# A change to a kernel

A Trainium2 kernel in raw Bass. Each change is traced through the code before it is run; then its result is given, and at the end why.

## The inputs

From the reference program:

~~~python
D_MODEL = 2048
BATCH = 1
SEQ = 128
DEPTH = 1
DEC_BATCH = 1
DEC_SEQ = 128
PAST_LEN = 128
GRID_W = 64
NORM_EPS = 1e-6
M_HEADS = 4
M_QK = 128
M_V = 256
M_CHUNK = 64
M_QK_W = M_HEADS * M_QK
M_V_W = M_HEADS * M_V
M_GATES = 4 * M_HEADS
A_HEADS = 16
A_KV = 4
A_GROUP = A_HEADS // A_KV
A_HD = 64
A_Q_W = A_HEADS * A_HD
A_KV_W = A_KV * A_HD
WINDOW = 128
ROPE_THETA = 10000.0
D_FF = 5632
N_MOD = 9
IN_SIZES = (M_QK_W, M_QK_W, M_V_W, M_V_W, M_GATES, A_Q_W, A_KV_W, A_KV_W, D_MODEL, D_MODEL)
IN_COLS = 2 * M_QK_W + 2 * M_V_W + M_GATES + A_Q_W + 2 * A_KV_W + 2 * D_MODEL
kernel_name = 'hybrid_mlstm_swa_flow_step'
~~~

The reference program's inputs, by name, type and shape:

~~~text
x_prompt: float32 [1, 128, 2048]
x_sample: float32 [1, 128, 2048]
cache_attn_k: float32 [1, 1, 128, 4, 64]
cache_attn_v: float32 [1, 1, 128, 4, 64]
state_mlstm_C: float32 [1, 1, 2, 4, 256, 128]
state_mlstm_n: float32 [1, 1, 2, 4, 128]
state_mlstm_m: float32 [1, 1, 2, 4]
c: float32 [1, 2048]
c_ctx: float32 [2048]
ada_w: float32 [1, 2048, 18432]
ada_b: float32 [1, 18432]
norm_ffn1_w: float32 [1, 2048]
ffn1_wi: float32 [1, 2048, 11264]
ffn1_wo: float32 [1, 5632, 2048]
norm_mix_w: float32 [1, 2048]
w_in: float32 [1, 2048, 8720]
mlstm_gate_b: float32 [1, 16]
mlstm_norm_w: float32 [1, 1024]
attn_q_norm_w: float32 [1, 64]
attn_k_norm_w: float32 [1, 64]
attn_sink: float32 [1, 16]
w_proj_m: float32 [1, 1024, 2048]
w_proj_a: float32 [1, 1024, 2048]
w_out: float32 [1, 2048, 2048]
norm_ffn2_w: float32 [1, 2048]
ffn2_wi: float32 [1, 2048, 11264]
ffn2_wo: float32 [1, 5632, 2048]
~~~

## The kernel

This version passes the check below. Parts that the changes do not touch are left out, as marked.

~~~python
from contextlib import ExitStack
import numpy as np
import concourse.bass as bass
from concourse import mybir
F32 = mybir.dt.float32
F32R = mybir.dt.float32r
ALU = mybir.AluOpType
ACT = mybir.ActivationFunctionType
AX = mybir.AxisListType
P = 128
D = 2048
KD = D // P
GROUPS = 2
CTX, LAT = 0, 1
TOK = GROUPS * P
CH = 512
NCH = D // CH
D_FF = 5632
FCH = D_FF // CH
MH, MQK, MV = 4, 128, 256
AH, AKV, HD = 16, 4, 64
NMOD = 9
# ... lines 23 to 34 left out
NG = 4 * MH
# ... lines 36 to 44 left out
AHEAD = 3
PAIRS = ((0, 0), (1, 0), (0, 1), (1, 1), (2, 0), (2, 1), (3, 0), (3, 1))
ADDED = 4 * (FCH - 2) + 1
Z_ORDER = (0, 1, 2, 3, 6, 7, 8, 4, 5)
RAW, SPL = 4, 4
SH1, SC1, G1, SH2, SC2, G2, SH3, SC3, G3 = range(NMOD)
# ... lines 51 to 56 stand in the diff
VEC_Z = (FCH - 2) * VEC
VEC_M = VEC_Z + VEC
VEC_O = VEC_M + 3 * VEC
VEC_F2 = VEC_O + VEC
# ... lines 61 to 73 left out
C_ID, C_SEL, C_TRI, C_MASK, C_COS, C_SIN, C_TWO = 0, 128, 160, 416, 672, 736, 800
C_W = 816
# ... lines 76 to 85 left out
    for half, pos in enumerate((np.arange(P) // GRID_W, np.arange(P) % GRID_W)):
# ... lines 87 to 98 left out
        self.eng, self.sem, self.n = eng, sem, 0
# ... lines 100 to 104 left out
def build(nc, I, O):
    ctx = ExitStack()
    with ctx:
        def sem(name):
            return ctx.enter_context(nc.semaphore(name))
# ... lines 110 to 113 left out
        def place(name, shape, dt=F32, at=None):
            if at is not None:
                top[0] = at
            size = 4 * int(np.prod(shape[1:]))
            t = nc.alloc_sbuf_tensor_at(name, shape, dt, offset=top[0])
            top[0] += (size + 31) // 32 * 32
            assert top[0] <= 229344, (name, top[0])
            return t
        x = place("x", [P, GROUPS, D])
        xT_hi = place("xT_hi", [P, KD, TOK], F32R)
        xT_lo = place("xT_lo", [P, KD, TOK], F32R)
# ... lines 125 to 128 left out
        cst = place("cst", [P, C_W])
        adacols = place("adacols", [P, NMOD * KD, GROUPS])
        ctile = place("ctile", [P, KD, 32])
        normw = place("normw", [P, 3, KD])
# ... lines 133 to 136 left out
        colrows = place("colrows", [80, P])
        diag = place("diag", [P, GROUPS, P], at=ROWS)
        gate_rows = place("gate_rows", [2 * KD, 2, P], at=ROWS)
        SLOT = top[0]
# ... lines 141 to 145 left out
        sg = place("sg", [P, GROUPS, CH])
        hT_hi = place("hT_hi", [P, 4, TOK], F32R)
        hT_lo = place("hT_lo", [P, 4, TOK], F32R)
        xm = place("xm", [P, KD, TOK], at=AFTER_ACC)
        Z = place("Z", [P, GROUPS, ZW], at=SLOT)
        SCR = top[0]
# ... lines 152 to 157 stand in the diff
        gate_bc = place("gate_bc", [P, GROUPS, D], at=SCR + 16384)
        top[0] = AFTER_ADA
        ada_bias = place("ada_bias", [P, 2, CH])
        ada_rows_sb = place("ada_rows_sb", [P, CH])
        AFTER_ROWS = top[0]
        wg_raw = place("wg_raw", [P, KD, NG])
        wg = place("wg", [P, KD, 2, NG], F32R)
# ... lines 165 to 171 left out
        MN = top[0]
        m_normw = place("m_normw", [P, MH * MV])
        biascol1 = place("biascol1", [P, 4 * (VCH2 - VCH1)], at=MN)
# ... lines 175 to 197 left out
        biascol = place("biascol", [P, 4 * (NMOD * NCH - VCH2)])
# ... lines 199 to 228 left out
        ps = nc.alloc_psum_tensor("ps", [P, 8, CH], F32)
# ... lines 230 to 232 left out
        hi_ready, lo_ready, units_done = sem("hi_ready"), sem("lo_ready"), sem("units_done")
        cst_landed, consts_landed, rows_landed, x_landed = sem("cst_landed"), sem("consts_landed"), sem("rows_landed"), sem("x_landed")
        cols_ps, cond_silu, zeroed = sem("cols_ps"), sem("cond_silu"), sem("zeroed")
        ada_landed, bias_landed = sems("ada_landed", 4), sems("bias_landed", 2)
        ada_x_landed = sems("ada_x_landed", 2)
        one_ready, mac_done, acc_T_done, acc_summed = sem("one_ready"), sem("mac_done"), sem("acc_T_done"), sem("acc_summed")
        ada_m_landed = sems("ada_m_landed", 2)
        ada_used, ada_rows_done = sem("ada_used"), sem("ada_rows_done")
        ada_sel_done, ada_cols_done = sem("ada_sel_done"), sem("ada_cols_done")
# ... lines 242 to 247 stand in the diff
        xn_dve, xn_act = sem("xn_dve"), sem("xn_act")
        norm_ps, xm_ready, xT_hi_ready, xT_lo_ready = sem("norm_ps"), sem("xm_ready"), sem("xT_hi_ready"), sem("xT_lo_ready")
        silu_done, h_done, hT_ps, hT_hi_ready, hT_lo_ready, acc_done = (
            sem("silu_done"), sem("h_done"), sem("hT_ps"), sem("hT_hi_ready"), sem("hT_lo_ready"), sem("acc_done"))
# ... lines 252 to 300 left out
        def _(sp):
            def bias(n):
                c = PRE_CHUNKS[n]
                at_least(sp, ada_rows_done, n - 1)
                src = I["ada_b"][0:1, c * CH:(c + 1) * CH].broadcast_to([GROUPS, CH])
                sp.dma_start(ada_bias[0:GROUPS, n % 2, :], src).then_inc(bias_landed[n % 2], 16)
            def ada_load(n, tiles=range(4)):
                c = PRE_CHUNKS[n]
                if 0 in tiles and n:
                    bias(n)
                for q in tiles:
                    w = I["ada_w"][0].rearrange("(q k p) n -> q p k n", k=4, p=P)[q]
                    if n in (3, 5, 7) and q < 2:
                        at_least(sp, ada_used, 4 * n + q - 7 if n > 3 else 0)
                        sp.dma_start(ada_x[:, q, :, :], w[:, :, c * CH:(c + 1) * CH]).then_inc(ada_x_landed[q], 16)
                    else:
                        at_least(sp, ada_used, 4 * n + q - (7 if n in (4, 6, 8) and q < 2 else 3))
                        sp.dma_start(ada_w_sb[:, q, :, :], w[:, :, c * CH:(c + 1) * CH]).then_inc(ada_landed[q], 16)
            def tile(ts, tx, src):
                at_least(sp, lo_ready, 2 * (ts + tx) - 2 * RAW + 2)
                sp.dma_start(raw_w[:, ts % RAW, :, :], src).then_inc(raw_landed[ts % RAW], 16)
            def rows(w, q):
                return w[0].rearrange("(q k p) n -> q p k n", k=4, p=P)[q]
            def ffn(f, t0):
                wi, wo = I[f"ffn{f + 1}_wi"], I[f"ffn{f + 1}_wo"]
                def ffn_in(i, ts, tx):
                    for part in range(2):
                        for q in range(4):
                            tile(ts + 4 * part + q, tx, rows(wi, q)[:, :, bass.ds(i * CH + part * D_FF, CH)])
                def ffn_out(j, ts, tx):
                    src = wo[0].rearrange("(q k p) n -> p q k n", k=4, p=P)
                    for n in range(NCH):
                        s = src[:, j:j + 1, :, n * CH:(n + 1) * CH] if isinstance(j, int) else \
# ... lines 334 to 351 stand in the diff
                with sp.Fori(2 - f, FCH - 1) as i:
                    ffn_in(i, t0 + 8, (i - 1) * 12)
                    ffn_out(i - 1, t0 + 16, (i - 1) * 12)
                ffn_in(FCH - 1, t0 + 8 + 12 * (FCH - 2), 0)
                src = wo[0].rearrange("(q k p) n -> p q k n", k=4, p=P)
                for m, (n, b) in enumerate(PAIRS):
                    tile(t0 + 16 + 12 * (FCH - 2) + m, 0, src[:, FCH - 2 + b, :, n * CH:(n + 1) * CH])
            ffn(0, U_F1 // 2)
            w_in = I["w_in"]
            for n, c in enumerate(Z_ORDER):
                at = c * CH + (NG if c >= 6 else 0)
# ... lines 363 to 377 left out
            def store(n, g):
                name = ("y_prompt", "y_sample")[g]
                sp.dma_start(O[name][0][:, n * CH:(n + 1) * CH], x[:, g, n * CH:(n + 1) * CH]).then_inc(out_landed, 16)
            for n in range(3):
                sp.wait_ge(x_updated, 2 * NCH + n + 1)
                for g in range(GROUPS):
                    store(n, g)
            sp.wait_ge(x_ctx, 3)
            store(3, CTX)
            sp.wait_ge(x_updated, 3 * NCH)
            store(3, LAT)
            sp.wait_ge(out_landed, 16 * 2 * NCH)
            sp.wait_ge(state_stored, 16 * 5)
            sp.wait_ge(kv_stored, 16 * 2)
        @blk.gpsimd
        def _(pool):
            pool.wait_ge(ada_used, 4 * 8)
            pool.memset(acc[:], 0.0).then_inc(acc_done, 1)
            pool.wait_ge(ada_used, 4 * ADA_PRE + 4)
            def all_rows(ap, n):
                return ap.broadcast_to([P, n])
            pool.dma_start(wg_raw[:], I["w_in"][0].rearrange("(k p) n -> p k n", p=P)[:, :, IN_GATES:IN_GATES + NG]).then_inc(wg_landed, 16)
# ... lines 400 to 411 left out
            for d in range(2):
                pool.dma_start(m0_row[32 * d + MH:32 * d + 2 * MH, :],
                             I["state_mlstm_m"][0, 0, d].rearrange("(h a) -> h a", a=1)).then_inc(misc_landed, 16)
            def gate_load(r):
                for g in range(GROUPS):
                    row = gate_dram[r].rearrange("(a k) g p -> g a k p", a=1)[g]
                    pool.dma_start(gate_bc[:, g, :].rearrange("q (k p) -> q k p", p=P),
                                   row.broadcast_to([P, KD, P])).then_inc(gate_landed, 16)
            def gate_store(r, at):
                pool.dma_start(gate_dram[r].rearrange("k g p -> (k g) p"), gate_rows[:, at, :]).then_inc(gate_stored, 16)
            pool.wait_ge(gate_rows_ready, 1)
            pool.dma_start(cst[:, C_TRI:], I["consts"][:, C_TRI:]).then_inc(consts_landed, 16)
# ... lines 424 to 446 left out
            chain = Chain(pool, pool_chain)
# ... lines 448 to 491 left out
        def _(pe):
            def ada_q(c, q):
                if q == 0:
                    at_least(pe, ada_rows_done, c)
                other = isinstance(c, int) and c in (3, 5, 7) and q < 2
                if other:
                    pe.wait_ge(ada_x_landed[q], 8 * (c - 1))
                else:
                    pe.wait_ge(ada_landed[q], landed(c, q))
                w = ada_x if other else ada_w_sb
                for j in range(4):
                    mm = pe.matmul(ps[32 * j:32 * j + 32, 6, :], ctile[:, 4 * q + j, :],
                                   w[:, q, j, :], start=(q == 0), stop=(q == 3))
                mm.then_inc(ada_used, 1)
            def ada_acc(c):
                for q in range(4):
                    ada_q(c, q)
# ... lines 509 to 523 left out
            def ada_sel(p, c):
                pe.wait_ge(ada_rows_done, p + 1)
                at_least(pe, ada_cols_done, c)
                for b in range(4):
                    mm = pe.matmul(ps[32 * b:32 * b + 32, 7, 0:P], cst[:, C_SEL:C_SEL + 32],
                                   ada_rows_sb[:, b * P:(b + 1) * P], start=True, stop=True)
                mm.then_inc(ada_sel_done, 1)
            def ada_T(c):
                pe.wait_ge(ada_blk_ready, c + 1)
                pe.transpose(ps[:, 7, P:2 * P], ada_rows_sb[:, 0:P], ident).then_inc(ada_T_done, 1)
# ... lines 534 to 548 left out
            def norm0(banks):
                pe.wait_ge(diag_ready, 2)
                for j in banks:
                    for b in range(2):
                        for g in range(GROUPS):
                            k = 2 * j + b
                            mm = pe.matmul(ps[:, j, b * TOK + g * P:b * TOK + (g + 1) * P],
                                           x[:, g, k * P:(k + 1) * P], diag[:, g, :], start=True, stop=True)
                    mm.then_inc(norm_ps, 1)
            def unit(us, ux, hi, lo, kb, banks, first, last, halves=(0, 1), groups=(CTX, LAT)):
                pe.wait_ge(lo_ready, us + ux + 1)
                slot = us % SPL
                for kk in halves:
                    for g in groups:
                        a_hi = hi[:, kb + kk, g * P:(g + 1) * P]
                        a_lo = lo[:, kb + kk, g * P:(g + 1) * P]
                        out = ps[:, banks + g, :]
                        pe.matmul(out, a_hi, w_hi[:, slot, kk, :], start=(first and kk == 0), stop=False)
                        pe.matmul(out, a_hi, w_lo[:, slot, kk, :], start=False, stop=False)
                        mm = pe.matmul(out, a_lo, w_hi[:, slot, kk, :], start=False, stop=(last and kk == 1))
                if 1 in halves and LAT in groups:
                    mm.then_inc(units_done, 1)
                return mm
            def x_chunk(us, ux, banks, between=None, stage=None):
                for k in range(8):
                    if stage is not None:
                        pe.wait_ge(xT_lo_ready, 8 * stage + k + 1)
                        if k == 0:
                            pe.wait_ge(xm_act, 8 * stage + 1)
                    unit(us + k, ux, xT_hi, xT_lo, 2 * k, banks, k == 0, k == 7)
                    if between:
                        between(k)
# ... lines 581 to 585 left out
            def ffn(f, u0, stage):
                def ffn_in(i, us, ux, ada=False):
# ... lines 588 to 593 left out
                    def u_between(k):
                        if ada:
                            if k == 5:
                                ada_quarter(i, 2)
                                ada_quarter(i, 3)
                                pe.wait_ge(ada_cols_done, 2 * i + 5)
                                gate_T((G1,))
                    first = isinstance(i, int) and i == 0
                    if not first:
                        pe.wait_ge(silu_done, FCH * f + i)
# ... lines 604 to 606 left out
                    if not first:
                        pe.wait_ge(h_done, FCH * f + i)
                        pe.wait_ge(acc_done, (ADDED + 4) * f + 4 * i - 3)
                    x_chunk(us + 8, ux, 2, u_between)
                def ffn_out(j, us, ux, between=None, mid=None):
                    for n in range(NCH):
                        banks = 4 if n % 2 == 0 else 2
                        if n == 0:
                            pe.wait_ge(hT_lo_ready, FCH * f + j + 1)
                        elif n == 1:
                            pe.wait_ge(h_done, FCH * f + j + 2)
# ... lines 618 to 625 left out
                def h_transposes(i):
                    pe.wait_ge(h_done, FCH * f + i + 1)
                    if isinstance(i, int) and i == FCH - 1:
                        pe.wait_ge(acc_done, (ADDED + 4) * f + ADDED)
                    elif not isinstance(i, int) or i:
                        pe.wait_ge(acc_done, (ADDED + 4) * f + 4 * i)
                    for b in range(4):
                        for g in range(GROUPS):
                            mm = pe.transpose(ps[:, 4 + b // 2, (b % 2) * TOK + g * P:(b % 2) * TOK + (g + 1) * P],
# ... lines 635 to 686 stand in the diff
                    def g_between(k):
                        if k == 1:
                            h_transposes(0)
                    x_chunk(u0 + 16, 0, 0, g_between)
                    pe.wait_ge(h_done, FCH + 1)
                    x_chunk(u0 + 24, 0, 2)
                    ffn_out(0, u0 + 32, 0)
                    h_transposes(1)
                def last():
# ... lines 696 to 698 left out
                    for m, (n, b) in enumerate(PAIRS[:6]):
                        if m in (0, 2):
                            pe.wait_ge(hT_lo_ready, FCH * f + FCH - 1 + m // 2)
                        if m == 1:
                            pe.wait_ge(h_done, FCH * f + FCH)
# ... lines 704 to 730 left out
                if f == 0:
                    with pe.Fori(2, FCH - 1) as i:
                        def sums():
                            pe.wait_ge(silu_done, i + 1)
# ... lines 735 to 738 left out
                else:
# ... lines 740 to 742 left out
                                vec_T(t + 4 * G3 - 1, vec_acc, t * VEC + VEC_F2, 6)
                        step(2 * t)
                        step(2 * t + 1, between)
                    pe.wait_ge(ada_cols_done, 4 * NMOD)
# ... lines 747 to 764 stand in the diff
            norm0(range(7, 8))
            ffn(0, U_F1, 0)
            norm(1)
            for m in range(2):
                x_chunk(U_IN + 8 * m, 0, 2 * m, None, 1 if m == 0 else None)
            pe.wait_ge(wg_ready, 1)
            for k in range(KD):
                for half, xT in enumerate((xT_hi, xT_lo)):
# ... lines 773 to 791 left out
            def scan_T():
# ... lines 793 to 795 left out
                pe.transpose(ps[:, 4, 40:40 + 2 * MH], n0_rows[:], cst[0:2 * MH, C_ID:C_ID + 2 * MH]).then_inc(mT_ps, 1)
            def m_last():
                pe.wait_ge(m_ready, 1)
                for d in range(2):
                    last = (P - 1, 0)[d]
# ... lines 801 to 1084 left out
        def _(act):
            chain = Chain(act, act_chain)
            def split(us, ux):
                if isinstance(ux, int) and us + ux >= U_END:
                    return
                slot = (us // 2) % RAW
                if us % 2 == 0:
                    act.wait_ge(raw_landed[slot], 16 * (us // 2 // RAW + 1) + ux * 2)
                at_least(act, units_done, us + ux - SPL + 1)
                half = us % 2
                act.copy(w_hi[:, us % SPL, :, :], raw_w[:, slot, 2 * half:2 * half + 2, :]).then_inc(hi_ready, 1)
# ... lines 1096 to 1117 left out
            def sumsq(s, n, g):
# ... lines 1119 to 1122 left out
                act.activation(sg[:, g, :], x[:, g, n * CH:(n + 1) * CH], ACT.Square,
                               accum_out=small[:, 4 * g + n:4 * g + n + 1]).then_inc(sumsq_ready, 1)
            def root_table():
                act.activation(small[:, 60:61], cst[:, C_ID:C_ID + 1], ACT.Sqrt)
            def root(s, g):
                act.wait_ge(var_ready, 2 * s + g + 1)
                act.activation(small[:, 12 + g:13 + g], small[:, 10 + g:11 + g], ACT.Sqrt).then_inc(root_ready, 1)
# ... lines 1130 to 1136 stand in the diff
                act.wait_ge(xn_act, q + 1)
                for b in range(2):
                    for g in range(GROUPS):
                        k = 4 * q + 2 + b
                        ins = act.activation(xm[:, k, g * P:(g + 1) * P], xm[:, k, g * P:(g + 1) * P], ACT.Identity,
                                             scale=acol[:, k, g:g + 1], bias=adacols[:, SH1 * KD + k, g:g + 1])
# ... lines 1143 to 1149 stand in the diff
                    act.wait_ge(norm_ps, norm_done(s, g, j))
                    for b in range(2):
                        k = 2 * j + b
                        ins = act.activation(xm[:, k, g * P:(g + 1) * P], ps[:, j, b * TOK + g * P:b * TOK + (g + 1) * P],
                                             ACT.Identity, scale=acol[:, k, g:g + 1], bias=adacols[:, sh * KD + k, g:g + 1])
                    ins.then_inc(xm_act, 1)
                def hi(j, done):
                    act.wait_ge(xm_act if j % 2 else xm_ready, base + done)
                    act.copy(xT_hi[:, 2 * j:2 * j + 2, :], xm[:, 2 * j:2 * j + 2, :]).then_inc(xT_hi_ready, 1)
# ... lines 1159 to 1181 left out
            def ffn(f, u0):
                def hT_hi_of(i):
                    act.wait_ge(hT_ps, FCH * f + i + 1)
                    act.copy(hT_hi[:].rearrange("p (a b) t -> p a (b t)", a=2), ps[:, 4:6, :]).then_inc(hT_hi_ready, 1)
                def hT2_hi_of_last():
                    act.wait_ge(hT_ps, FCH * (f + 1))
                    act.wait_ge(mac_done, VEC_Z if f == 0 else VEC_F2 + 4 * VEC)
                    act.copy(hT2_hi[:].rearrange("p (a b) t -> p a (b t)", a=2), ps[:, 4:6, :]).then_inc(hT_hi_ready, 1)
                def ffn_in(i, us, ux, ada=False, last=False, g3=None):
                    first = isinstance(i, int) and i == 0
                    for k in range(16):
# ... lines 1193 to 1213 left out
                        if k == 7:
                            act.wait_ge(units_done, us + ux + 8)
                            if not first:
                                act.wait_ge(h_done, FCH * f + i)
                            act.activation(sg[:], ps[:, 0:2, :], ACT.Silu).then_inc(silu_done, 1)
                def step(i, ux, g3=None):
                    ffn_in(i, u0 + 16, ux, f == 0 and (not isinstance(i, int) or i > 1), False, g3)
                    for k in range(8):
                        split(u0 + 32 + k + AHEAD, ux)
                        if f == 0:
                            if k == 5:
                                ada_dve(i + 1, 1)
                def prologue():
                    for q in range(4):
# ... lines 1228 to 1247 stand in the diff
                                ada_tile(VCH1 + 1, q, 2 * q)
                if f == 0:
                    prologue()
                else:
# ... lines 1252 to 1261 left out
                for e in range(13):
# ... lines 1263 to 1265 left out
                    if f == 0 and e == 6:
                        act.wait_ge(h_done, FCH)
# ... lines 1268 to 1272 left out
                if f == 0:
# ... lines 1274 to 1278 left out
                    sumsq(1, 3, CTX)
                    root(1, CTX)
                    split(U_IN + 1, 0)
            act.dma_start(cst[:, 0:C_TRI], I["consts"][:, 0:C_TRI]).then_inc(cst_landed, 16)
            for n, name in enumerate(("c_ctx", "c", "norm_ffn1_w", "norm_mix_w", "norm_ffn2_w")):
# ... lines 1284 to 1296 stand in the diff
            for n in range(NCH):
                for g in range(GROUPS):
                    sumsq(0, n, g)
            for g in range(GROUPS):
                root(0, g)
            def xn_copy(n):
                j = 2 * n + 1
                act.wait_ge(norm_ps, j + 1)
                act.copy(xm[:, 2 * j:2 * j + 2, :].rearrange("p a t -> p (a t)"), ps[:, j, :]).then_inc(xn_act, 1)
# ... lines 1306 to 1310 left out
            act.copy(wg[:, :, 0, :], wg_raw[:]).then_inc(wg_hi_ready, 1)
            def evict(n):
                c, banks = Z_ORDER[n], (0, 2, 0, 2, 6, 6, 6, 4, 6)[n]
                act.wait_ge(units_done, U_IN + 8 * n + 8)
# ... lines 1315 to 1323 left out
            for v in range(32):
# ... lines 1325 to 1328 left out
                if v == 10:
                    act.wait_ge(consts_landed, 16)
                    act.copy(ident_r[:], cst[:, C_ID:C_ID + P])
                    act.copy(mask_r[:].rearrange("p d t -> p (d t)"), cst[:, C_MASK:C_MASK + 2 * P]).then_inc(masks_ready, 1)
                if v == 18:
                    act.wait_ge(absf_ready, 1)
                    chain(act.activation(exp_negm[:], absf[:], ACT.Exp, scale=-1.0))
                    act.activation(den[:], exp_negm[:], ACT.Ln, bias=1.0).then_inc(softplus_ready, 1)
# ... lines 1337 to 1345 left out
            def decays_of(i):
# ... lines 1347 to 1349 left out
                for hd in range(MH):
                    ins = act.activation(decays[:, i % 2, hd, :], ps[:, 4 + i % 2, hd * P:(hd + 1) * P], ACT.Exp,
                                         bias=apad[:, d, g * MH + hd:g * MH + hd + 1], scale=-1.0)
                ins.then_inc(decays_ready, 1)
            def sv_copy(p):
                if p == 0:
                    act.wait_ge(CT_ps, 4)
                for n in range(2 * p, 2 * p + 2):
                    act.wait_ge(sv_ps, n + 1)
                    act.copy(num[:, n, :], ps[:, 2 + n % 2, 0:MV + 1]).then_inc(sv_copied, 1)
            def exps(i):
# ... lines 1361 to 1363 left out
                for c in range(heads):
                    col = 4 * i + c if i < 4 else AH + 2 * (i - 4) + c
# ... lines 1366 to 1488 left out
        def _(dve):
            chain = Chain(dve, dve_chain)
            def split(us, ux):
                if isinstance(ux, int) and us + ux >= U_END:
                    return
                slot, half = (us // 2) % RAW, us % 2
                dve.wait_ge(hi_ready, us + ux + 1)
                dve.tensor_tensor(w_lo[:, us % SPL, :, :], raw_w[:, slot, 2 * half:2 * half + 2, :],
                                  w_hi[:, us % SPL, :, :].bitcast(F32), ALU.subtract).then_inc(lo_ready, 1)
            def ada_rows(c, par, uses):
                dve.wait_ge(ada_used, 4 * c + 4)
                dve.wait_ge(bias_landed[par], uses)
                at_least(dve, ada_T_done, c)
                dve.tensor_tensor(ada_rows_sb[:], ps[:, 6, :], ada_bias[:, par, :], ALU.add).then_inc(ada_rows_done, 1)
# ... lines 1503 to 1506 left out
            def ada_blk(c):
                dve.wait_ge(ada_sel_done, c + 1)
                dve.tensor_copy(ada_rows_sb[:, 0:P], ps[:, 7, 0:P]).then_inc(ada_blk_ready, 1)
            def ada_cols(p, c=None):
                dve.wait_ge(ada_T_done, p + 1)
                at = c if c is not None else PRE_CHUNKS[p] if p < ADA_PRE else p
                dve.tensor_copy(adacols[:, bass.ds(4 * at, 4), :],
                                ps[:, 7, P:2 * P].rearrange("p (b x) -> p b x", x=32)[:, :, 0:GROUPS]).then_inc(ada_cols_done, 1)
            def sum_cols(c, n, bank, bias, done=None):
# ... lines 1516 to 1520 left out
                dve.tensor_tensor(adacols[:, bass.ds(4 * c, 4), :], small[:, 48:56].rearrange("p (g b) -> p b g", g=GROUPS),
                                  bias.unsqueeze(2).to_broadcast([P, 4, GROUPS]),
                                  ALU.add).then_inc(ada_cols_done, 1)
# ... lines 1524 to 1543 left out
            def scale(s, sc):
                dve.wait_ge(ada_cols_done, 4 * (sc + 1))
                dve.scalar_tensor_tensor(
                    acol[:], adacols[:, sc * KD:(sc + 1) * KD, :], 1.0,
                    normw[:, s, :].unsqueeze(2).to_broadcast([P, KD, GROUPS]), ALU.add, ALU.mult).then_inc(acol_ready, 1)
            def variance(s, g, squares):
                dve.wait_ge(sumsq_ready, 2 * NCH * s + squares)
                chain(dve.tensor_reduce(small[:, 8 + g:9 + g], small[:, 4 * g:4 * g + NCH], AX.X, ALU.add))
                dve.tensor_scalar(small[:, 10 + g:11 + g], small[:, 8 + g:9 + g], 1.0 / D, EPS, ALU.mult, ALU.add).then_inc(var_ready, 1)
# ... lines 1553 to 1556 left out
            def xn_copy(n):
                j = 2 * n
                dve.wait_ge(norm_ps, j + 1)
                dve.tensor_copy(xm[:, 2 * j:2 * j + 2, :].rearrange("p a t -> p (a t)"), ps[:, j, :]).then_inc(xn_dve, 1)
            def low(j, at):
                dve.wait_ge(xT_hi_ready, at)
                dve.tensor_tensor(xT_lo[:, 2 * j:2 * j + 2, :], xm[:, 2 * j:2 * j + 2, :],
                                  xT_hi[:, 2 * j:2 * j + 2, :].bitcast(F32), ALU.subtract).then_inc(xT_lo_ready, 1)
            def norm0_quarter(q):
                ks = slice(4 * q, 4 * q + 4)
                dve.wait_ge(ada_cols_done, 2 * q + 2)
                dve.scalar_tensor_tensor(
                    acol[:, ks, :], adacols[:, SC1 * KD + 4 * q:SC1 * KD + 4 * q + 4, :], 1.0,
                    normw[:, 0, ks].unsqueeze(2).to_broadcast([P, 4, GROUPS]), ALU.add, ALU.mult).then_inc(acol_ready, 1)
                dve.wait_ge(acol_ready, q + 1)
                dve.wait_ge(xn_dve, q + 1)
                for b in range(2):
                    for g in range(GROUPS):
                        k = 4 * q + b
# ... lines 1576 to 1588 stand in the diff
                    for b in range(2):
                        k = 2 * j + b
                        ins = dve.tensor_scalar(xm[:, k, g * P:(g + 1) * P], ps[:, j, b * TOK + g * P:b * TOK + (g + 1) * P],
                                                acol[:, k, g:g + 1], adacols[:, sh * KD + k, g:g + 1], ALU.mult, ALU.add)
# ... lines 1593 to 1614 left out
            def ffn(f, u0):
# ... lines 1616 to 1630 left out
                def ffn_in(i, us, ux, ada=None, g3=None):
                    first = isinstance(i, int) and i == 0
                    for k in range(16):
# ... lines 1634 to 1643 left out
                        if k == 15:
                            dve.wait_ge(units_done, us + ux + 16)
                            dve.wait_ge(silu_done, FCH * f + i + 1)
                            if not first:
                                dve.wait_ge(hT_ps, FCH * f + i)
                            dve.tensor_tensor(h[:], sg[:], ps[:, 2:4, :], ALU.mult).then_inc(h_done, 1)
                def ffn_out(j, us, ux, ada=None, g3=None):
                    for k in range(8):
# ... lines 1652 to 1665 left out
                        if k % 2:
                            n = k // 2
                            c = slice(n * CH, (n + 1) * CH)
                            banks = 4 if n % 2 == 0 else 2
                            dve.wait_ge(units_done, us + ux + k + 1)
                            dve.wait_ge(acc_done, (ADDED + 4) * f + 4 * j + n + 1)
                            dve.tensor_tensor(acc[:, :, c], acc[:, :, c], ps[:, banks:banks + 2, :], ALU.add).then_inc(acc_done, 1)
                        if ada is not None and k == 7:
                            ada_blk(j + 8)
                def last(ada):
                    i, e0, done = FCH - 1, u0 + 32 + 24 * (FCH - 2), (ADDED + 4) * f + ADDED
                    cols = [slice(n * CH, (n + 1) * CH) for n in range(NCH)]
                    def added(n):
                        c = cols[n]
                        dve.wait_ge(units_done, e0 + (6, 8, 12)[n])
                        dve.wait_ge(acc_done, done + n)
                        dve.tensor_tensor(acc[:, :, c], acc[:, :, c], ps[:, 2 * n:2 * n + 2, :], ALU.add).then_inc(acc_done, 1)
# ... lines 1683 to 1688 left out
                    def fourth_added(g):
                        c = cols[3]
                        dve.scalar_tensor_tensor(x[:, g, c], acc[:, g, c], 0.5, x[:, g, c], ALU.mult, ALU.add).then_inc(
# ... lines 1692 to 1723 left out
                    if f == 0:
                        scale(1, SC2)
                        split(U_IN, 0)
                        variance(1, CTX, 2 * NCH - 1)
                        diagonal(1, CTX)
                    dve.wait_ge(units_done, e0 + 16)
                    fourth_gated(LAT).then_inc(acc_done, 1)
                    dve.wait_ge(acc_done, done + 4)
                    fourth_added(LAT)
# ... lines 1733 to 1761 stand in the diff
                    prologue()
                else:
                    ffn_in(0, u0, 0)
                    ffn_in(1, u0 + 16, 0)
# ... lines 1766 to 1773 left out
                else:
# ... lines 1775 to 1779 left out
                    last(None)
            dve.memset(ada_bias[:], 0.0).then_inc(bias_zeroed, 1)
# ... lines 1782 to 1784 left out
            dve.memset(adacols[:, G1 * KD:(G1 + 1) * KD, :], 0.0)
            dve.memset(m0_row[:], 0.0)
            dve.memset(apad[:], 0.0)
            for t in scan:
                ins = dve.memset(t[:], NEG)
# ... lines 1790 to 1810 stand in the diff
            dve.wait_ge(xT_lo_ready, 16)
            dve.memset(Z[:, :, ZV:ZO].rearrange("p g (h v) -> p g h v", h=MH)[:, :, :, MV:VW], 1.0).then_inc(ones_ready, 1)
            dve.wait_ge(wg_hi_ready, 1)
# ... lines 1814 to 1852 left out
            def maxima_cols():
# ... lines 1854 to 1856 left out
                dve.tensor_tensor(mt[:], bcol[:], mcol[:], ALU.add).then_inc(mt_ready, 1)
# ... lines 1858 to 1896 left out
            def inter_add(n):
                d, hd = n // MH, n % MH
                col = d * GROUPS * MH + MH + hd
# ... lines 1900 to 1935 left out
            def maxima(i):
                heads = 4 if i < 4 else 2
                col = 4 * i if i < 4 else AH + 2 * (i - 4)
# ... lines 1939 to 2122 left out
def kernel(**inputs):
# ... lines 2124 to 2126 left out
    arrays, I, O = {}, {}, {}
    for name in INPUTS + ["consts"]:
        a = np.ascontiguousarray(shape_constants() if name == "consts" else inputs[name])
        arrays[f"in_{name}"] = a
        I[name] = nc.dram_tensor(f"in_{name}", a.shape, F32, kind="ExternalInput").ap()
    for name, shape in OUTPUTS:
        O[name] = nc.dram_tensor(f"out_{name}", shape, F32, kind="ExternalOutput").ap()
# ... lines 2134 to 2136 left out
~~~

## The check

Each version is built for the chip and then run in the instruction-level simulator with its race detector on. The run must end, and the outputs must be finite and agree with the reference within bounds. A version can fail by a data race, a semaphore race, a deadlock, NaN or inf, wrong values, a read of memory that it has not written, or a refusal by the build. The simulator fills memory that was never written with NaN and refuses most reads of bytes that still belong to an earlier tile. The race detector takes semaphore waits and drains, with what follows from them, as order. Queue order serves between TensorE's matmuls and transposes, except in the row-tile case below; on another engine it does not order a compute instruction's write after an earlier compute instruction's read, whatever the distance. It also counts as data races, when nothing orders them, two engines on one PSUM bank and 32-partition quadrant, reads included; two matmuls from different row tiles of one tiling mode into one bank and quadrant; and two Pool instructions in which different Q7 cores both read or both write the same 16 partitions, the cores being counted from each operand's start partition. A wait on an engine's compute instruction covers its earlier compute instructions. Most reads of SBUF or PSUM bytes last written under another tensor's name are refused, padding included.

## Change 1, to the kernel above

~~~diff
--- before.py
+++ after.py
@@ -51,6 +51,11 @@
 ADA_PRE = 8
 PRE_CHUNKS = [v * 4 + q for q in range(4) for v in (SC1, SH1)] + [4 * G1]
 QT = 6
+G_0, U_0, G_1, U_1 = 0, D_FF, CH, CH + D_FF
+PRE_TILES = ((0, G_0), (0, U_0), (0, U_1), (1, U_1), (1, G_0), (1, U_0), (0, G_1), (1, G_1),
+             (2, G_0), (2, U_0), (2, G_1), (3, G_0), (3, U_0), (3, G_1), (2, U_1), (3, U_1))
+Q_UNIT = (0, 6, 16, 22)
+PRE_BANKS = {G_0: 0, U_0: 2, G_1: 4, U_1: 4}
 VCH = 4 * SC3
 VCH1, VCH2 = ADA_PRE + 1, VCH - 1
 VEC = 2 * KD
@@ -152,6 +157,7 @@
         ada_w_sb = place("ada_w_sb", [P, 4, 4, CH])
         AFTER_ADA = top[0]
         vec_acc = place("vec_acc", [P, GROUPS, CH], at=SLOT + 32768)
+        u1_half = place("u1_half", [P, GROUPS, CH], at=SLOT + 32768)
         assert top[0] <= SCR
         biasrows = place("biasrows", [4 * (NMOD * NCH - VCH1), P], at=SLOT + 32768)
         ada_m = [place("ada_m0", [P, 4, CH], at=SLOT + 8192)]
@@ -242,6 +248,8 @@
         sumsq_ready, var_ready, root_ready, diag_ready = sem("sumsq_ready"), sem("var_ready"), sem("root_ready"), sem("diag_ready")
         gT_ps, gT_ready, ada_blk_ready, ada_T_done = sem("gT_ps"), sem("gT_ready"), sem("ada_blk_ready"), sem("ada_T_done")
         ctile_zeroed = sem("ctile_zeroed")
+        biasrows_landed, biascol_copied = sem("biasrows_landed"), sem("biascol_copied")
+        u1_half_copied, u1_summed = sem("u1_half_copied"), sem("u1_summed")
         bias_zeroed, xm_act, acol_ready = sem("bias_zeroed"), sem("xm_act"), sem("acol_ready")
         gate_rows_ps, gate_rows_ready, gate_stored, gate_landed = (
             sem("gate_rows_ps"), sem("gate_rows_ready"), sem("gate_stored"), sem("gate_landed"))
@@ -334,18 +342,28 @@
                             src[:, bass.ds(j, 1), :, n * CH:(n + 1) * CH]
                         tile(ts + n, tx, s.rearrange("p a k n -> p (a k) n"))
                 if f == 0:
-                    for q in range(4):
-                        ada_load(2 * q)
-                        if q == 0:
-                            sp.wait_ge(bias_zeroed, 1)
-                            bias(0)
-                        ada_load(2 * q + 1)
-                        for n, col in enumerate((0, D_FF, CH)):
-                            tile(t0 + 3 * q + n, 0, rows(wi, q)[:, :, col:col + CH])
-                    for q in range(4):
-                        if q < 2:
-                            ada_load(ADA_PRE, (2 * q, 2 * q + 1))
-                        tile(t0 + 12 + q, 0, rows(wi, q)[:, :, CH + D_FF:2 * CH + D_FF])
+                    def pre_tiles(first, end):
+                        for n in range(first, end):
+                            q, col = PRE_TILES[n]
+                            tile(t0 + n, 0, rows(wi, q)[:, :, col:col + CH])
+                    sp.dma_start(x[:, CTX, :], I["x_prompt"][0]).then_inc(x_landed, 16)
+                    sp.dma_start(x[:, LAT, :], I["x_sample"][0]).then_inc(x_landed, 16)
+                    ada_load(0)
+                    sp.wait_ge(bias_zeroed, 1)
+                    bias(0)
+                    ada_load(1)
+                    pre_tiles(0, 3)
+                    ada_load(2)
+                    ada_load(3)
+                    pre_tiles(3, 7)
+                    ada_load(4)
+                    pre_tiles(7, 8)
+                    ada_load(5)
+                    pre_tiles(8, 11)
+                    ada_load(6)
+                    ada_load(7)
+                    pre_tiles(11, 16)
+                    ada_load(ADA_PRE)
                     ffn_out(0, t0 + 16, 0)
                 else:
                     ffn_in(0, t0, 0)
@@ -635,52 +653,91 @@
                                               h[:, g, b * P:(b + 1) * P], ident)
                     mm.then_inc(hT_ps, 1)
                 def prologue():
-                    for q in range(4):
-                        a, b = 2 * q + 2, 2 * q + 3
-                        for m in range(QT):
-                            if q < 3 and m == 4:
-                                if q == 0:
-                                    pe.wait_ge(xn_act, 4)
-                                ada_sel(a, a)
-                                ada_q(b, 0)
-                                ada_T(a)
-                                for r in range(1, 4):
-                                    ada_q(b, r)
-                            kb = 4 * q + 2 * (m % 2)
-                            pe.wait_ge(xT_lo_ready, kb // 2 + 1)
-                            for half in range(2):
-                                if q < 3 and m == 4 and half == 1:
-                                    ada_sel(b, b)
-                                unit(u0 + QT * q + m, 0, xT_hi, xT_lo, kb, 2 * (m // 2), kb == 0, kb == KD - 2, (half,))
-                                if q == 0 and m == 2 and half == 0:
-                                    ada_q(a, 2)
-                                if q == 0 and m == 2 and half == 1:
-                                    ada_q(a, 3)
-                                if 0 < q < 3 and m == 3 and half == 0:
-                                    ada_q(a, m)
-                            if q < 3 and m == 4:
-                                ada_T(b)
-                            if q == 0 and m == 0:
-                                pe.wait_ge(xn_dve, 4)
-                            if q < 3 and m < (3 if q else 2):
-                                ada_q(a, m)
-                            if q == 3 and m >= 4:
-                                ada_q(ADA_PRE, m - 4)
-                def second():
-                    def u_between(k):
-                        if k < 2:
-                            ada_q(ADA_PRE, k + 2)
-                        if k == 1:
-                            pe.wait_ge(silu_done, 2)
-                            h_transposes(0)
+                    def pre_unit(m, half):
+                        q, col = PRE_TILES[m // 2]
+                        kb = 4 * q + 2 * (m % 2)
+                        pe.wait_ge(xT_lo_ready, kb // 2 + 1)
+                        first, last = kb == 0 or (col, kb) == (U_1, KD // 2), kb == KD - 2 or (col, kb) == (U_1, KD // 2 - 2)
+                        banks = 2 if col == U_1 and q > 1 else PRE_BANKS[col]
+                        return unit(u0 + m, 0, xT_hi, xT_lo, kb, banks, first, last, (half,))
+                    def whole(*ms):
+                        for m in ms:
+                            pre_unit(m, 0)
+                            mm = pre_unit(m, 1)
+                        return mm
+                    def under_two(c, m):
+                        pre_unit(m, 0)
+                        ada_sel(c, c)
+                        pre_unit(m, 1)
+                        ada_T(c)
+                        whole(m + 1)
+                    whole(0)
+                    pe.wait_ge(xn_dve, 4)
+                    whole(1)
+                    ada_q(2, 0)
+                    whole(2)
+                    ada_q(2, 1)
+                    whole(3)
+                    ada_q(2, 2)
+                    ada_q(2, 3)
+                    pe.wait_ge(xn_act, 4)
+                    pre_unit(4, 0)
+                    ada_sel(2, 2)
+                    ada_q(3, 0)
+                    ada_T(2)
+                    pre_unit(4, 1)
+                    ada_q(3, 1)
+                    ada_q(3, 2)
+                    ada_q(3, 3)
+                    whole(5)
+                    ada_sel(3, 3)
+                    ada_T(3)
+                    whole(6, 7, 8, 9)
+                    ada_q(4, 0)
+                    whole(10)
+                    ada_q(4, 1)
+                    whole(11)
+                    pe.wait_ge(u1_half_copied, 1)
+                    whole(12)
+                    ada_q(4, 2)
+                    ada_q(4, 3)
+                    pre_unit(13, 0)
+                    ada_sel(4, 4)
+                    pre_unit(13, 1)
+                    ada_q(5, 0)
+                    ada_T(4)
+                    for r in range(1, 4):
+                        ada_q(5, r)
+                    under_two(5, 14)
+                    for m in range(16, 20):
+                        whole(m)
+                        ada_q(6, m - 16)
+                    pre_unit(20, 0)
+                    ada_sel(6, 6)
+                    ada_q(7, 0)
+                    ada_T(6)
+                    for r in range(1, 4):
+                        ada_q(7, r)
+                    pre_unit(20, 1)
+                    ada_sel(7, 7)
+                    whole(21)
+                    ada_T(7)
+                    whole(22, 23, 24, 25, 26, 27)
                     pe.wait_ge(h_done, 1)
-                    x_chunk(u0 + 24, 0, 2, u_between)
+                    whole(28, 29)
+                    pe.wait_ge(silu_done, 2)
+                    h_transposes(0)
+                    ada_q(ADA_PRE, 0)
+                    ada_q(ADA_PRE, 1)
+                    whole(30)
+                    ada_q(ADA_PRE, 2)
+                    ada_q(ADA_PRE, 3)
+                    whole(31)
                     ffn_out(0, u0 + 32, 0)
                     ada_sel(ADA_PRE, ADA_PRE)
                     h_transposes(1)
                 if f == 0:
                     prologue()
-                    second()
                 else:
                     ffn_in(0, u0, 0)
                     pe.wait_ge(silu_done, FCH + 1)
@@ -747,18 +804,24 @@
                     gate_T((G3,))
                 last()
             pe.wait_ge(cst_landed, 16)
-            pe.wait_ge(rows_landed, 96)
-            pe.transpose(ps[:, 0, 0:80], colrows[:, :], cst[0:80, C_ID:C_ID + 80])
-            pe.transpose(ps[:, 0, 80:188], biasrows[:, :], cst[0:108, C_ID:C_ID + 108]).then_inc(cols_ps, 1)
+            pe.wait_ge(rows_landed, 80)
+            pe.transpose(ps[:, 7, 0:80], colrows[:, :], cst[0:80, C_ID:C_ID + 80]).then_inc(cols_ps, 1)
+            pe.wait_ge(biasrows_landed, 16)
+            pe.transpose(ps[:, 5, 0:108], biasrows[:, :], cst[0:108, C_ID:C_ID + 108]).then_inc(cols_ps, 1)
             pe.wait_ge(cond_silu, 1)
             pe.wait_ge(one_ready, 1)
-            ada_acc(0)
+            ada_q(0, 0)
+            ada_q(0, 1)
+            norm0(range(4))
+            ada_q(0, 2)
+            ada_q(0, 3)
+            norm0(range(4, 5))
+            pe.wait_ge(biascol_copied, 3)
             ada_sel(0, 0)
+            norm0(range(5, 6))
             ada_T(0)
-            norm0(range(4))
             ada_acc(1)
             ada_sel(1, 1)
-            norm0(range(4, 6))
             ada_T(1)
             norm0(range(6, 7))
             pe.wait_ge(ada_cols_done, 2)
@@ -1130,7 +1193,7 @@
             def norm0_quarter(q):
                 def hi(j):
                     act.copy(xT_hi[:, 2 * j:2 * j + 2, :], xm[:, 2 * j:2 * j + 2, :]).then_inc(xT_hi_ready, 1)
-                split(QT * q, 0)
+                split(Q_UNIT[q], 0)
                 act.wait_ge(xm_ready, q + 1)
                 hi(2 * q)
                 act.wait_ge(acol_ready, q + 1)
@@ -1143,7 +1206,7 @@
                 ins.then_inc(xm_act, 1)
                 act.wait_ge(xm_act, q + 1)
                 hi(2 * q + 1)
-                split(QT * q + 1, 0)
+                split(Q_UNIT[q] + 1, 0)
             def norm(s, sh, u0):
                 base = 4 + 8 * (s - 1)
                 def modulate(j, g):
@@ -1228,20 +1291,25 @@
                         norm0_quarter(q)
                         if q == 0:
                             xn_copy(3)
-                        for m in range(2, QT):
-                            split(u0 + QT * q + m, 0)
-                    act.wait_ge(units_done, u0 + 20)
+                        for m in range(Q_UNIT[q] + 2, Q_UNIT[q] + QT):
+                            split(u0 + m, 0)
+                        if q == 1:
+                            act.wait_ge(units_done, u0 + 8)
+                            act.copy(u1_half[:], ps[:, 4:6, :]).then_inc(u1_half_copied, 1)
+                            for m in range(12, 16):
+                                split(u0 + m, 0)
+                    act.wait_ge(units_done, u0 + 24)
                     act.activation(sg[:], ps[:, 0:2, :], ACT.Silu).then_inc(silu_done, 1)
-                    for u in range(24, 24 + AHEAD):
-                        split(u0 + u, 0)
-                    act.wait_ge(units_done, u0 + 24)
+                    for m in range(28, 28 + AHEAD):
+                        split(u0 + m, 0)
+                    act.wait_ge(units_done, u0 + 28)
                     act.wait_ge(h_done, 1)
                     act.activation(sg[:], ps[:, 4:6, :], ACT.Silu).then_inc(silu_done, 1)
-                    for k in range(16):
-                        split(u0 + 24 + AHEAD + k, 0)
-                        if k == 2:
+                    for m in range(28 + AHEAD, 40 + AHEAD):
+                        split(u0 + m, 0)
+                        if m == 33:
                             hT_hi_of(0)
-                        if k == 4:
+                        if m == 35:
                             act.wait_ge(ada_used, 4 * VCH1)
                             for q in range(2):
                                 ada_tile(VCH1, q, 1 + 2 * q)
@@ -1284,13 +1352,11 @@
                 src = I[name].rearrange("(k p) -> k p", p=P) if len(I[name].shape) == 1 else \
                     I[name].rearrange("a (k p) -> (a k) p", p=P)
                 act.dma_start(colrows[16 * n:16 * n + 16, :], src).then_inc(rows_landed, 16)
-            act.dma_start(biasrows[:], I["ada_b"][0:1, VCH1 * CH:].rearrange("a (k p) -> (a k) p", p=P)).then_inc(rows_landed, 16)
-            act.dma_start(x[:, CTX, :], I["x_prompt"][0]).then_inc(x_landed, 16)
-            act.dma_start(x[:, LAT, :], I["x_sample"][0]).then_inc(x_landed, 16)
+            act.dma_start(biasrows[:], I["ada_b"][0:1, VCH1 * CH:].rearrange("a (k p) -> (a k) p", p=P)).then_inc(biasrows_landed, 16)
             act.wait_ge(cols_ps, 1)
             act.wait_ge(ctile_zeroed, 1)
             act.activation(ctile[:, :, 0:GROUPS].rearrange("p k g -> p g k"),
-                           ps[:, 0, 0:GROUPS * KD].rearrange("p (g k) -> p g k", g=GROUPS),
+                           ps[:, 7, 0:GROUPS * KD].rearrange("p (g k) -> p g k", g=GROUPS),
                            ACT.Silu).then_inc(cond_silu, 1)
             root_table()
             act.wait_ge(x_landed, 32)
@@ -1576,13 +1642,13 @@
                         ins = dve.tensor_scalar(xm[:, k, g * P:(g + 1) * P], xm[:, k, g * P:(g + 1) * P],
                                                 acol[:, k, g:g + 1], adacols[:, SH1 * KD + k, g:g + 1], ALU.mult, ALU.add)
                 ins.then_inc(xm_ready, 1)
-                split(QT * q, 0)
+                split(Q_UNIT[q], 0)
                 low(2 * q, 2 * q + 1)
                 if q == 0:
                     xn_copy(3)
                 dve.wait_ge(xm_act, q + 1)
                 low(2 * q + 1, 2 * q + 2)
-                split(QT * q + 1, 0)
+                split(Q_UNIT[q] + 1, 0)
             def norm(s, sh, u0):
                 def modulate(j, g):
                     dve.wait_ge(norm_ps, norm_done(s, g, j))
@@ -1733,29 +1799,32 @@
                 def prologue():
                     for q in range(4):
                         norm0_quarter(q)
-                        for m in range(2, QT):
-                            split(u0 + QT * q + m, 0)
+                        for m in range(Q_UNIT[q] + 2, Q_UNIT[q] + QT if q != 1 else Q_UNIT[2]):
+                            split(u0 + m, 0)
                         if q < 3:
                             for c in range(2 * q + 2, 2 * q + 4):
                                 ada_rows(c, c % 2, 16 * (c // 2 + 1))
                                 ada_blk(c)
                                 ada_cols(c)
-                    split(u0 + 24, 0)
-                    dve.wait_ge(units_done, u0 + 22)
+                    split(u0 + 28, 0)
+                    dve.wait_ge(units_done, u0 + 26)
                     dve.wait_ge(silu_done, 1)
                     dve.tensor_tensor(h[:], sg[:], ps[:, 2:4, :], ALU.mult).then_inc(h_done, 1)
-                    for u in range(25, 24 + AHEAD):
-                        split(u0 + u, 0)
+                    for m in range(29, 28 + AHEAD):
+                        split(u0 + m, 0)
                     c = ADA_PRE
-                    for k in range(8):
-                        split(u0 + 24 + AHEAD + k, 0)
-                        if k == 2:
+                    for m in range(28 + AHEAD, 32 + AHEAD):
+                        split(u0 + m, 0)
+                        if m == 33:
                             hT_lo_of(0)
-                            ada_rows(c, 0, 16 * (c // 2 + 1))
+                    ada_rows(c, 0, 16 * (c // 2 + 1))
                     dve.wait_ge(units_done, u0 + 32)
+                    dve.wait_ge(u1_half_copied, 1)
+                    dve.tensor_tensor(u1_half[:], u1_half[:], ps[:, 2:4, :], ALU.add).then_inc(u1_summed, 1)
                     dve.wait_ge(silu_done, 2)
                     dve.wait_ge(hT_ps, 1)
-                    dve.tensor_tensor(h[:], sg[:], ps[:, 2:4, :], ALU.mult).then_inc(h_done, 1)
+                    dve.wait_ge(u1_summed, 1)
+                    dve.tensor_tensor(h[:], sg[:], u1_half[:], ALU.mult).then_inc(h_done, 1)
                     ffn_out(0, u0 + 32, 0)
                     ada_blk(c)
                 if f == 0:
@@ -1790,21 +1859,23 @@
             ins.then_inc(zeroed, 1)
             dve.wait_ge(cols_ps, 1)
             dve.wait_ge(cond_silu, 1)
-            chain(dve.tensor_copy(normw[:].rearrange("p s k -> p (s k)"), ps[:, 0, 32:80]),
-                  dve.tensor_copy(biascol1[:], ps[:, 0, 80:152]),
-                  dve.tensor_copy(biascol[:], ps[:, 0, 152:188]))
-            ada_rows(0, 0, 16)
-            ada_blk(0)
-            ada_cols(0)
+            dve.tensor_copy(normw[:].rearrange("p s k -> p (s k)"), ps[:, 7, 32:80]).then_inc(biascol_copied, 1)
+            dve.wait_ge(cols_ps, 2)
+            dve.tensor_copy(biascol1[:], ps[:, 5, 0:72]).then_inc(biascol_copied, 1)
+            dve.tensor_copy(biascol[:], ps[:, 5, 72:108]).then_inc(biascol_copied, 1)
+            dve.wait_ge(biascol_copied, 3)
             for g in range(GROUPS):
                 variance(0, g, 2 * NCH)
             for g in range(GROUPS):
                 diagonal(0, g)
             for n in range(2):
                 xn_copy(n)
+            ada_rows(0, 0, 16)
+            xn_copy(2)
+            ada_blk(0)
+            ada_cols(0)
             ada_rows(1, 1, 16)
             ada_blk(1)
-            xn_copy(2)
             ada_cols(1)
             ffn(0, U_F1)
             norm(1, SH2, U_IN)
~~~

### Trace

1. Hunks, in order.
   - Constants: `PRE_TILES` (16 tiles, 32 units), `Q_UNIT`, `PRE_BANKS`.
   - `u1_half`, 4096 bytes at `SLOT + 32768`, where `vec_acc` and `biasrows` also sit.
   - Semaphores `biasrows_landed`, `biascol_copied`, `u1_half_copied`, `u1_summed`.
   - SP: x loads move here; ada loads and tiles are interleaved anew.
   - PE: a new `prologue` merges `second`; banks 0-7.
   - PE startup: column transposes go to banks 7 and 5; `norm0` calls are reordered.
   - ACT: split positions, the `u1_half` copy, two Silus, startup DMAs, ctile from bank 7.
   - DVE: split positions, the sum into `u1_half`, startup copies without `chain`.

2. Startup counts. Five names give `rows_landed` 5*16 = 80, and PE waits for 80. `biasrows` has its own semaphore, 16. `x_landed` still gets two increments of 16 and ACT waits for 32. SP issues the x loads before any wait. These counts close.

3. Is bank 7 or 5 overwritten while it is read? ACT reads bank 7 after `cols_ps` 1. DVE reads it after `cond_silu`. DVE reads bank 5 after `cols_ps` 2, giving `biascol_copied` 3. After the column transposes and before its wait for 3, PE writes only banks 6 and 0-4 (`ada_q`, `norm0(range(4))`, `norm0(range(4, 5))`). Bank 7 (`ada_sel(0, 0)`) and bank 5 (`norm0(range(5, 6))`) follow `pe.wait_ge(biascol_copied, 3)`. The copies that lost `chain` are covered by DVE's own wait for 3. Closed.

4. Can startup deadlock? PE needs `diag_ready` 2 before `norm0(range(4))`. DVE reaches `diagonal` from x, ACT's roots and the column transposes, all independent of `norm0`. DVE then copies banks 0 and 2 (`norm_ps` 1, 3) and waits for `ada_used` 4, which PE reaches with no further DVE help. `xn_copy(2)` wants `norm_ps` 5, issued before PE's `ada_sel(0, 0)`. That matmul wants `ada_rows_done` 1, already produced. `ada_blk(0)` and `ada_T(0)` then alternate. `norm0(range(6, 7))` enters bank 6 after `ada_sel(1, 1)`, hence after rows 1. No cycle.

5. Accumulation groups, unit by unit.
   - G_0: units 0, 1, 8, 9, 16, 17, 22, 23 in banks 0-1, start at kb 0, stop at kb 14.
   - U_0: units 2, 3, 10, 11, 18, 19, 24, 25 in banks 2-3.
   - U_1 lower half: units 4-7 in banks 4-5, kb 0-6, stop at 6.
   - G_1: units 12-15, 20, 21, 26, 27 in banks 4-5.
   - U_1 upper half: units 28-31 in banks 2-3, kb 8-14, with the start flag from `(col, kb) == (U_1, KD // 2)`.
   
   Every column gets 16 K blocks. The two U_1 halves are summed by DVE, so the arithmetic closes.

6. Does a group enter a bank still being read? Units 0-5 need `lo_ready`, whose chain through `hi_ready` covers earlier DVE and ACT xn copies of banks 0-5. Bank 6 waits for `xn_dve` 4 before `ada_q(2, 0)`; bank 7 waits for `xn_act` 4 before `ada_sel(2, 2)`. G_1 starts at unit 12 after `u1_half_copied` 1. Units 28+ wait for `h_done` 1, the reader of banks 2-3. `h_transposes(0)` enters banks 4-5 after `silu_done` 2. `ffn_out` enters banks 4-5 after `hT_lo_ready` and banks 2-3 at n = 1 after `h_done` 2, which follows the sum's read. The Silu thresholds (24, 28) and DVE's 26 and 32 equal last unit plus one. Closed.

7. xT readiness: quarter 1 is first used at unit 6, quarter 2 at 16, quarter 3 at 22; `Q_UNIT` is (0, 6, 16, 22). ACT splits 0-5, 6-11, 12-15, 16-21, 22-27, 28-30, 31-42; DVE splits 0-5, 6-15, 16-21, 22-27, 28, 29-30, 31-34. Both run in unit order, and the ends 43 and 35 match the old 24+3+16 and 24+3+8. Closed.

8. Does the SP order stall? `tile(n)` needs `lo_ready` 2n-6.
   - `ada_load(3)` q = 3 needs `ada_used` 12: PE gets there on tiles 0-1, loaded.
   - Tile 6 needs lo 6: tiles 0-2 suffice.
   - `ada_load(4)` q = 3 needs 16: PE has used unit 4 only.
   - `ada_load(5)` q = 3 needs 20: `ada_q(4, 3)` follows unit 12, tile 6, loaded.
   - Tile 10 needs lo 14: units 12-13 come from tile 6, and ACT's split 13 needs `units_done` 10.
   - `ada_load(6)` q = 3 needs 24: `ada_q(5, 3)` follows unit 13.
   - `ada_load(7)` q = 3 needs 28: units 16-19 use tiles 8-9, loaded.
   - Tile 15 needs lo 24: units 22-23 use tile 11.
   - Bias waits n-1 are 7 at most.
   
   No stall.

9. Engine cycles in the middle. DVE's split 15 needs ACT's, which needs `units_done` 12; PE runs units 10 and 11 before waiting for `u1_half_copied`, and ACT copies after `units_done` 8. `ada_sel(4, 4)` wants rows 4, which follow split 15: reachable. At the end DVE does split 28, then h; ACT does Silu 1 before split 28; PE waits for `h_done` 1 before unit 28. ACT's split 33 needs 30 units, and units 28-29 come before PE's `silu_done` 2 wait. Split 34 needs unit 30, whose neighbour `ada_q(ADA_PRE, 0)` wants rows 8, done. DVE's `ada_rows` for chunk 8 wants bias 16*5, the fifth even load. Closed.

10. `u1_half` bytes. ACT writes under that name after `units_done` 8, following the `biasrows` transpose in PE order. DVE's read-modify-write waits for `u1_half_copied`; the multiply waits for `u1_summed`. h is overwritten after `hT_ps` 1; sg is rewritten after `h_done` 1. The sum reads one PSUM and one SBUF operand, both legal.

11. Can `vec_acc` be written before the multiply ends? Its writer is in left-out lines. ACT requests chunk 9 only after split 35, hence `units_done` 32, which alone does not order it after the multiply. If DVE accumulates (the loader is named `ada_dve`), its first access after the prologue follows `ffn_out`. That waits for units PE issues after `h_done` 2, which orders it. The bytes of `ada_x` are unprinted too. Neither shows a fault.

12. Forecast: no certain fault is found. The riskiest new access is the sum in `u1_half` and the multiply after it, on bytes shared with `vec_acc`. Printed waits `u1_half_copied` and `u1_summed` close its inside, and PE's `h_done` 2 wait closes its end for what follows. A pass is expected, with the unseen aliases as the remaining risk.

Verdict before the run: it passes the check (chance of passing: 79 in 100).

### Result

The version passed the check. It also gave the right result on a Trainium2 chip.

## Why change 1 passed

A near version failed with a data race:

~~~text
PsumBankConflict: PSUM bank conflict (core 0): Activation READ(ps) and the earlier PE WRITE(ps) both use PSUM bank 7, partitions 0-31, and nothing orders them: the earlier instruction is PE instruction #2 and engine Activation is only synchronized with PE instructions through #1.
Prior Instruction I-1050 :  PE Matmult wait:S[biasrows_landed]>=16 out=[dt.float32@ps_set+3664:[[4096, 128], [1, 108]]] in=[dt.float32@cst_55_set:[[816, 108], [1, 108]], dt.float32@biasrows_76_set:[[128, 108], [1, 128]]] start_tensor_calc=True stop_tensor_calc=True is_transpose=True tile_size=(128, 128) tile_position=(0, 0)  update:S[cols_ps]++1
[cut]
~~~

From that version to this one:

~~~diff
--- before.py
+++ after.py
@@ -658,5 +658,7 @@
                         kb = 4 * q + 2 * (m % 2)
                         pe.wait_ge(xT_lo_ready, kb // 2 + 1)
-                        return unit(u0 + m, 0, xT_hi, xT_lo, kb, PRE_BANKS[col], kb == 0, kb == KD - 2, (half,))
+                        first, last = kb == 0 or (col, kb) == (U_1, KD // 2), kb == KD - 2 or (col, kb) == (U_1, KD // 2 - 2)
+                        banks = 2 if col == U_1 and q > 1 else PRE_BANKS[col]
+                        return unit(u0 + m, 0, xT_hi, xT_lo, kb, banks, first, last, (half,))
                     def whole(*ms):
                         for m in ms:
@@ -806,5 +808,5 @@
             pe.transpose(ps[:, 7, 0:80], colrows[:, :], cst[0:80, C_ID:C_ID + 80]).then_inc(cols_ps, 1)
             pe.wait_ge(biasrows_landed, 16)
-            pe.transpose(ps[:, 7, 80:188], biasrows[:, :], cst[0:108, C_ID:C_ID + 108]).then_inc(cols_ps, 1)
+            pe.transpose(ps[:, 5, 0:108], biasrows[:, :], cst[0:108, C_ID:C_ID + 108]).then_inc(cols_ps, 1)
             pe.wait_ge(cond_silu, 1)
             pe.wait_ge(one_ready, 1)
@@ -815,5 +817,5 @@
             ada_q(0, 3)
             norm0(range(4, 5))
-            pe.wait_ge(biascol_copied, 1)
+            pe.wait_ge(biascol_copied, 3)
             ada_sel(0, 0)
             norm0(range(5, 6))
@@ -1856,9 +1858,11 @@
                 ins = dve.memset(t[:], NEG)
             ins.then_inc(zeroed, 1)
+            dve.wait_ge(cols_ps, 1)
+            dve.wait_ge(cond_silu, 1)
+            dve.tensor_copy(normw[:].rearrange("p s k -> p (s k)"), ps[:, 7, 32:80]).then_inc(biascol_copied, 1)
             dve.wait_ge(cols_ps, 2)
-            dve.tensor_copy(normw[:].rearrange("p s k -> p (s k)"), ps[:, 7, 32:80])
-            dve.tensor_copy(biascol1[:], ps[:, 7, 80:152])
-            dve.tensor_copy(biascol[:], ps[:, 7, 152:188]).then_inc(biascol_copied, 1)
-            dve.wait_ge(biascol_copied, 1)
+            dve.tensor_copy(biascol1[:], ps[:, 5, 0:72]).then_inc(biascol_copied, 1)
+            dve.tensor_copy(biascol[:], ps[:, 5, 72:108]).then_inc(biascol_copied, 1)
+            dve.wait_ge(biascol_copied, 3)
             for g in range(GROUPS):
                 variance(0, g, 2 * NCH)
~~~

The place most easily broken is startup, where one bank could be in use by two engines. The first transpose writes `ps[:, 7, 0:80]` and raises `cols_ps` to 1. ACT then reads bank 7 into `ctile` while PE may already run the second transpose. Here that transpose writes `ps[:, 5, 0:108]`, another bank.

The near version wrote `ps[:, 7, 80:188]`. Its message prints that output at `ps+3664`, which is 7*512 + 80, and says ACT knew PE only through instruction #1. The columns are disjoint, yet bank and quadrant match. That rule is in the message, and the Trainium skill's PSUM page says such a pair raises a hardware error even at disjoint columns.

The other bank 7 reader is ordered too: DVE has `dve.wait_ge(cond_silu, 1)` before copying `normw`. The near version's DVE waited for `cols_ps` 2 only, so its reads could also have met ACT's (not run). Each of the three DVE copies raises `biascol_copied`, and `pe.wait_ge(biascol_copied, 3)` precedes `ada_sel(0, 0)` in bank 7 and `norm0(range(5, 6))` in bank 5.

The trace in hindsight. The forecast was right. Step 3 decided it: it put ACT's read after `cols_ps` 1, DVE's bank 7 read after `cond_silu`, and both PE reuses after `biascol_copied` 3. Step 3 did not say outright that the second transpose may run beside ACT's bank 7 read, the pair the near version's message names. Step 6 rested on partly left-out ACT lines for its `xn_copy` order. Step 8 skipped `ada_load(ADA_PRE)`: its q = 3 needs `ada_used` 32, which `ada_q(7, 3)` gives after the first half of unit 20. Step 11 rested on left-out lines for `vec_acc`, and on a guess about who writes it. The pass settles those doubts for the checker; the correct chip result shows that one run only.

To carry over. When one wait for several PE writes is split so that a reader starts after the first, check that each later PE write before the reader's release lands in another PSUM bank or quadrant, since disjoint columns do not help.
